# A change to a kernel

A Trainium2 kernel in raw Bass. Each change is traced through the code before it is run; then its result is given, and at the end why.

## The inputs

From the reference program:

~~~python
D_MODEL = 2048
BATCH = 1
SEQ = 512
DEPTH = 1
CHUNK = 64
WINDOW = 128
WIN_CHUNKS = WINDOW // CHUNK
HEAD_DIM = 64
ATTN_WIDTH = D_MODEL // 2
N_Q_HEADS = ATTN_WIDTH // HEAD_DIM
N_KV_HEADS = 2
Q_PER_KV = N_Q_HEADS // N_KV_HEADS
KV_WIDTH = N_KV_HEADS * HEAD_DIM
POOL_WIDTH = D_MODEL - ATTN_WIDTH
POOL_WINDOWS = (2, 4, 8, 16)
N_POOL_GROUPS = len(POOL_WINDOWS)
POOL_GROUP = POOL_WIDTH // N_POOL_GROUPS
MIX_WIDTH = ATTN_WIDTH + POOL_WIDTH
MIX_IN = ATTN_WIDTH + 2 * KV_WIDTH + POOL_WIDTH
N_MEM = 256
X_HEADS = 4
X_HEAD_DIM = 128
X_WIDTH = X_HEADS * X_HEAD_DIM
N_GROUPS = 4
EXPERTS_PER_GROUP = 8
N_EXPERTS = N_GROUPS * EXPERTS_PER_GROUP
TOP_K = 2
D_FF_EXPERT = D_MODEL // 4
MOE_BLOCK = 128
EPS = 1e-6
NEG_INF = -1e30
kernel_name = "hybrid_swa_pool_memxattn_hmoe"
_drawn_inputs = setup_inputs
def setup_inputs(seed: int = 0) -> dict:
    key = jax.random.key(seed)
    ks = jax.random.split(key, 25)
    f32 = jnp.float32
    nrm = lambda k, shape, scale: jax.random.normal(k, shape, f32) * scale
    gain = lambda k, shape: 1.0 + 0.02 * jax.random.normal(k, shape, f32)
    L = DEPTH
    return {
        "x": nrm(ks[0], (BATCH, SEQ, D_MODEL), 1.0),
        "mem": nrm(ks[1], (BATCH, N_MEM, D_MODEL), 1.0),
        "mix_norm_g": gain(ks[2], (L, D_MODEL)),
        "w_in": nrm(ks[3], (L, D_MODEL, MIX_IN), D_MODEL ** -0.5),
        "q_norm_g": gain(ks[4], (L, HEAD_DIM)),
        "k_norm_g": gain(ks[5], (L, HEAD_DIM)),
        "sink_logits": nrm(ks[6], (L, N_Q_HEADS), 0.5),
        "pool_w": nrm(ks[7], (L, N_POOL_GROUPS, POOL_GROUP, POOL_GROUP), POOL_GROUP ** -0.5),
        "pool_scale": gain(ks[8], (L, POOL_WIDTH)),
        "w_out": nrm(ks[9], (L, MIX_WIDTH, D_MODEL), MIX_WIDTH ** -0.5),
        "xattn_norm_g": gain(ks[10], (L, D_MODEL)),
        "mem_norm_g": gain(ks[11], (L, D_MODEL)),
        "xq_w": nrm(ks[12], (L, D_MODEL, X_WIDTH), D_MODEL ** -0.5),
        "xkv_w": nrm(ks[13], (L, D_MODEL, 2 * X_WIDTH), D_MODEL ** -0.5),
        "xq_norm_g": gain(ks[14], (L, X_HEAD_DIM)),
        "xk_norm_g": gain(ks[15], (L, X_HEAD_DIM)),
        "xo_w": nrm(ks[16], (L, X_WIDTH, D_MODEL), X_WIDTH ** -0.5),
        "ffn_norm_g": gain(ks[17], (L, D_MODEL)),
        "router_group_w": nrm(ks[18], (L, D_MODEL, N_GROUPS), D_MODEL ** -0.5),
        "router_group_b": nrm(ks[19], (L, N_GROUPS), 0.01),
        "router_expert_w": nrm(ks[20], (L, N_GROUPS, D_MODEL, EXPERTS_PER_GROUP), D_MODEL ** -0.5),
        "router_expert_b": nrm(ks[21], (L, N_GROUPS, EXPERTS_PER_GROUP), 0.01),
        "expert_w_gate": nrm(ks[22], (L, N_EXPERTS, D_MODEL, D_FF_EXPERT), D_MODEL ** -0.5),
        "expert_w_up": nrm(ks[23], (L, N_EXPERTS, D_MODEL, D_FF_EXPERT), D_MODEL ** -0.5),
        "expert_w_down": nrm(ks[24], (L, N_EXPERTS, D_FF_EXPERT, D_MODEL), D_FF_EXPERT ** -0.5),
    }
def setup_inputs(seed=0):
    import zlib
    import numpy as np
    out = dict(_drawn_inputs(seed))
    spreads = {}
    factors = {'mix_norm_g': 2.712,
     'q_norm_g': 6.319,
     'k_norm_g': 8.0,
     'sink_logits': 3.421,
     'xattn_norm_g': 8.0,
     'mem_norm_g': 5.878,
     'xq_norm_g': 5.533,
     'xk_norm_g': 8.0,
     'router_group_b': 32.384,
     'router_expert_b': 47.192,
     'ffn_norm_g': 8.0}
    for name, (base, spread) in spreads.items():
        noise = np.random.default_rng([zlib.crc32(name.encode()), seed]).standard_normal(out[name].shape)
        drawn = base * np.exp(spread * noise) if base else spread * noise
        out[name] = jnp.asarray(drawn.astype(out[name].dtype))
    for name, factor in factors.items():
        out[name] = (out[name] * factor).astype(out[name].dtype)
    return out
~~~

## The kernel

This version passes the check below. Parts that the changes do not touch are left out, as marked.

~~~python
from contextlib import ExitStack
import concourse.bass as bass
from concourse import mybir
P = 128
F32 = mybir.dt.float32
I32 = mybir.dt.int32
U32 = mybir.dt.uint32
ALU = mybir.AluOpType
ACT = mybir.ActivationFunctionType
AX = mybir.AxisListType.X
ds = bass.ds
D = 2048
S = 512
NT = S // P
KD = D // P
HD = 64
NH = 16
CHUNK = 64
WIN = 3 * CHUNK
QKV = 1280
NCT = 18
NM = 256
XW = 512
XH = 4
XD = 128
POOLT = 8
NG, EPG = 4, 8
# ... lines 28 to 32 left out
SLOTS = 64
# ... lines 34 to 42 left out
def hybrid_block(nc, x, mem, mix_norm_g, w_in, q_norm_g, k_norm_g, sink_logits, pool_w, pool_scale,
# ... lines 44 to 48 left out
    with ExitStack() as ctx:
        def sb(name, shape, dt=F32):
            return ctx.enter_context(nc.sbuf_tensor(name, shape, dt))
        def sem(name):
            return ctx.enter_context(nc.semaphore(name))
        ring = sb("weight_ring", [P, NSLOT * CHK])
        X = sb("residual", [P, NT, D])
        H = sb("transposed_acts", [P, KD, S])
        PB = sb("proj_buffer", [P, NCT * S])
        kx = sb("memory_keys_T", [P, XH, NM])
        vx = sb("memory_values", [P, NM // P, XW])
        ident = sb("identity", [P, P])
        ones = sb("ones", [P, P])
        blk = sb("head_blocks", [P, P])
# ... lines 63 to 68 stand in the diff
        sm = sb("softmax_stats", [P, 6, 8])
        cols = sb("slot_columns", [SLOTS, 4], I32)
        io = sb("ramp64", [P, 64])
        tok = sb("token_ids", [P, NT])
        ps = ctx.enter_context(nc.psum_tensor("ps", [P, 8, 512], F32))
        def slot(s):
            return ring[:, s * CHK:(s + 1) * CHK]
        hs = PB[:, 0:2 * D].rearrange("p (b d) -> p b d", b=2)
        proj = PB[:, :].rearrange("p (c s) -> p c s", s=S)
        qx = PB[:, 4096:6144].rearrange("p (h s) -> p h s", s=S)
        SX = PB[:, 6144:8192].rearrange("p (b n) -> p b n", b=2)
        sqx = PB[:, 6144:7168].rearrange("p (b n) -> p b n", b=2)
# ... lines 81 to 84 left out
        yidx = PB[0:SLOTS, 8960:8960 + TCOL].bitcast(I32)
        gate = PB[0:SLOTS, 9024:9024 + TCOL]
        meta = PB[0:1, 9088:9088 + NOVER + 1].bitcast(I32)
# ... lines 88 to 93 stand in the diff
        act_t = Hf[:, 2048:2048 + KF * SLOTS]
        sil = Hf[:, 2304:2304 + KF * SLOTS]
        gu = Hf[:, 2560:2560 + FF]
        scr = ring[:, NA * CHK:NSLOT * CHK]
        memx = scr[:, 0:4096].rearrange("p (t d) -> p t d", t=2)
        memT = scr[:, 4096:8192].rearrange("p (k m) -> p k m", m=NM)
        sqm = scr[:, 8192:9216]
        rtm = scr[:, 9216:10240]
        bias = scr[:, 0:3072].rearrange("p (h n) -> p h n", n=WIN)
# ... lines 103 to 106 left out
        kdup = scr[:, 10240:11392].rearrange("p (g n) -> p g n", g=2)
        vA = scr[:, 11392:11904].rearrange("p (t c) -> p t c", t=NT)
        sq = scr[:, 12416:13440].rearrange("p (b n) -> p b n", b=2)
        rt = scr[:, 13440:14464].rearrange("p (b n) -> p b n", b=2)
        vB = scr[:, 13440:14464].rearrange("p (e t c) -> p e t c", e=2, t=NT)
        wsum = scr[:, 14464:15520].rearrange("p (b n) -> p b n", b=2)
        vTp = scr[:, 15520:16096]
# ... lines 114 to 117 left out
        G_MIX, G_XAT, G_MEM, G_FFN = 0, KD, 2 * KD, 3 * KD
        G_POOL = 4 * KD
        G_Q, G_K, G_XQ, G_XK = (G_POOL + POOLT + j for j in range(4))
        landed = [sem(f"landed{s}") for s in range(NSLOT)]
        used = sem("chunks_used")
        mem_in = [sem("mem_in0"), sem("mem_in1")]
        x_in = sem("x_in")
        gain_in = sem("gain_in")
        small_in = sem("small_in")
        consts = sem("consts")
        eps_set = sem("eps_set")
        gain_turned = sem("gain_turned")
# ... lines 130 to 137 stand in the diff
        xk_sq = sem("xk_sq")
        xk_ss = sem("xk_ss")
# ... lines 140 to 142 left out
        q_sq = sem("q_sq")
        q_ss = sem("q_ss")
        q_root = sem("q_root")
        q_ready = sem("q_ready")
        q_recip = sem("q_recip")
        k_padded = sem("k_padded")
        k_ready = sem("k_ready")
        v_copied = sem("v_copied")
        v_turned = sem("v_turned")
        v_ready = sem("v_ready")
# ... lines 153 to 174 left out
        x_added = sem("x_added")
        router_in = sem("router_in")
        tri_ready = sem("tri_ready")
        xq_done = sem("xq_done")
        xq_sq = sem("xq_sq")
        xq_ss = sem("xq_ss")
# ... lines 181 to 191 left out
        logits_done = sem("logits_done")
# ... lines 193 to 216 left out
        stored = sem("stored")
# ... lines 218 to 221 left out
        w_in_v = w_in[0].rearrange("(k p) n -> p k n", p=P)
# ... lines 223 to 225 left out
        pool_v = pool_w[0].rearrange("g (k p) n -> p (g k) n", p=P)
        early = []
# ... lines 228 to 241 stand in the diff
                early.append((c, w_out_v[:, 4 * c:4 * c + 4, n * 512:(n + 1) * 512], 512))
        SEQ_XQ = len(early)
# ... lines 244 to 256 left out
        def chunk(n, width):
            return slot(early[n][0]).rearrange("p (k n) -> p k n", n=width)
        def chunk_landed(eng, n):
            eng.wait_ge(landed[early[n][0]], 16 * (loads_before[n] + 1))
# ... lines 261 to 297 left out
            return (j + 4) % NSLOT
        @block.sync
# ... lines 300 to 306 stand in the diff
                    sp.wait_ge(used, SEQ_POOL + 1)
                    sp.wait_ge(d_ready, 8)
# ... lines 309 to 312 left out
                if last:
                    sp.wait_ge(used, last[-1] + 1)
                sp.dma_start(slot(s).rearrange("p (k n) -> p k n", n=width), src).then_inc(landed[s], 16)
            for j in range(8, 12):
                s = expert_slot(j)
                sp.wait_ge(o_done, 28)
                sp.dma_start(slot(s).rearrange("p (k n) -> p k n", n=D), expert_chunk(0, j)).then_inc(landed[s], 16)
# ... lines 320 to 343 left out
        def _(pool):
            links = [0]
            def link(ins):
                links[0] += 1
                ins.then_inc(pool_link, 1)
                pool.wait_ge(pool_link, links[0])
# ... lines 350 to 413 left out
            pool.wait_ge(used, SEQ_POOL + 1)
# ... lines 415 to 417 left out
            for grp in range(NG):
                pool.dma_start(wr[:, :, NG + grp * EPG:NG + (grp + 1) * EPG],
# ... lines 420 to 426 stand in the diff
            pool.wait_ge(h_turned, 4 * 14)
            g.memset(hs[:, :, :], 0.0).then_inc(xs_clear, 1)
# ... lines 429 to 433 left out
            def scatter(b, par):
                wait_past(pool, scattered[par], b * 8 - 8 * par)
                g.tensor_copy(cols[:, 2 + par:3 + par], yidx[:, ds(b, 1)]).then_inc(idx_copied, 1)
# ... lines 437 to 479 left out
        def _(act):
            a = nc.scalar
            links = [0]
            def link(ins):
                links[0] += 1
                ins.then_inc(act_link, 1)
                act.wait_ge(act_link, links[0])
            grow = PB[0:NGR, 8192:8192 + P]
            for r0, v in ((G_MIX, mix_norm_g), (G_XAT, xattn_norm_g), (G_MEM, mem_norm_g), (G_FFN, ffn_norm_g),
                          (G_POOL, pool_scale)):
                act.dma_start(grow[r0:r0 + v.shape[1] // P, :], v[0].rearrange("(k p) -> k p", p=P)).then_inc(gain_in, 16)
            for r0, v in ((G_Q, q_norm_g), (G_K, k_norm_g)):
                for c in range(2):
# ... lines 493 to 518 stand in the diff
            for b in range(2):
# ... lines 520 to 558 stand in the diff
                    a.activation(Ssb[:, h, :], Ssb[:, h, :], ACT.Exp, bias=sm[:, 1, h:h + 1],
                                 accum_out=sm[:, 2, h:h + 1]).then_inc(exp_done, 1)
                a.activation(sm[:, 4, :], sm[:, 3, :], ACT.Exp).then_inc(exp_done, 1)
                act.wait_ge(used, SEQ_U + i + 1)
                a.activation(proj[:, 10 + i, :], ps[:, 4, :], ACT.Copy).then_inc(u_ready, 1)
                for j in (1, 3):
                    act.wait_ge(pt_turned, 4 * i + j + 1)
                    a.activation(PT[:, j, :], ps[:, j, 0:384], ACT.Copy).then_inc(pt_act, 1)
            for tt in range(NT):
                act.wait_ge(a_turned, 2 * tt + 2)
                b = 2 * (tt % 2) + 1
                a.activation(H[:, 4:8, tt * P:(tt + 1) * P], ps[:, b, :].rearrange("p (k n) -> p k n", n=P),
                             ACT.Copy).then_inc(aT_act, 1)
            for m in range(8):
# ... lines 573 to 589 stand in the diff
                a.activation(rtx[:, f % 2, :], ps[:, f, :], ACT.Sqrt, bias=eps[:, 0:1], scale=1.0 / XD
                             ).then_inc(xq_root, 1)
            act.wait_ge(qx_ready, XH)
            def xexps(t):
                act.wait_ge(xmax_done, t + 1)
                for h in range(XH):
                    c = (t % 2) * 4 + h
                    a.activation(SX[:, t % 2, h * NM:(h + 1) * NM],
                                 ps[:, 5 * (t % 2) + h // 2, (h % 2) * NM:(h % 2 + 1) * NM], ACT.Exp,
                                 bias=sm[:, 1, c:c + 1], scale=XD ** -0.5,
                                 accum_out=sm[:, 2, c:c + 1]).then_inc(xexp_done, 1)
            xexps(0)
            for t in range(NT):
                if t + 1 < NT:
# ... lines 604 to 612 stand in the diff
            a.activation(rq["et"], rq["dt"], ACT.Exp).then_inc(texp_done, 1)
            def block_act(b, par):
                act.wait_ge(used, b * 12 + (UE + 8))
                a.activation(gu, ps[:, 0, :], ACT.Copy).then_inc(gu_copied, 1)
# ... lines 617 to 620 left out
                act.wait_ge(used, b * 12 + (UE + 12))
                wait_past(act, scattered[par], b * 8 - 8 * par)
                a.activation(y4[0:SLOTS, par, 0:4:2, :], ps[0:SLOTS, 4:8:2, :], ACT.Copy,
                             scale=gate[:, ds(b, 1)]).then_inc(y_act, 1)
# ... lines 625 to 638 left out
        def _(dve):
            v = nc.vector
            links = [0]
            def link(ins):
                links[0] += 1
                ins.then_inc(dve_link, 1)
# ... lines 645 to 664 stand in the diff
                v.scalar_tensor_tensor(out=kx[:, 2 * b:2 * b + 2, :].rearrange("p h n -> p (h n)"),
# ... lines 666 to 673 stand in the diff
                link(v.tensor_scalar(ramp[:, lv, :], cnt16, w, None, ALU.min))
                link(v.reciprocal(ramp[:, lv, :], ramp[:, lv, :]))
                r = v.tensor_scalar(ramp[:, lv, :], ramp[:, lv, :], w, None, ALU.mult)
# ... lines 677 to 707 stand in the diff
                    dve.wait_ge(bias_built, 2)
                    dve.wait_ge(small_in, 48)
                if i == 2:
                    dve.wait_ge(bias_reset, 2 + NH)
                for n, j in enumerate((0, 2, 1, 3)):
                    dve.wait_ge(scores_done, 4 * i + n + 1)
                    v.scalar_tensor_tensor(out=Ssb[:, 2 * j:2 * j + 2, :],
                                           in0=ps[:, j, 0:2 * WIN].rearrange("p (h n) -> p h n", n=WIN),
                                           scalar=HD ** -0.5, in1=bias[:, 8 * g + 2 * j:8 * g + 2 * j + 2, :],
                                           op0=ALU.mult, op1=ALU.add).then_inc(scores_read, 1)
                dve.wait_ge(scores_read, 4 * i + 4)
                link(v.tensor_reduce(sm[:, 0, :], Ssb[:, :, :], AX, ALU.max))
                sinks = sink[:, 8 * g:8 * g + 8].rearrange("p (a b) -> p b a", b=2)
                smv = sm[:, :, :].rearrange("p r (b a) -> p r b a", b=2)
# ... lines 722 to 727 stand in the diff
                for j in (0, 2):
                    dve.wait_ge(pt_turned, 4 * i + j + 1)
                    v.tensor_copy(PT[:, j, :], ps[:, j, 0:384]).then_inc(pt_dve, 1)
                dve.wait_ge(pv_done, i + 1)
                v.tensor_tensor(a_rows[:, t, g * 512:(g + 1) * 512].rearrange("p (a b d) -> p b a d", b=2, d=HD),
                                ps[:, 5, :].rearrange("p (b a d) -> p b a d", b=2, d=HD),
                                wide(smv[:, 5].unsqueeze(3), P, 2, 4, HD), ALU.mult).then_inc(a_ready, 1)
            for tt in range(NT):
                dve.wait_ge(a_turned, 2 * tt + 1)
                v.tensor_copy(H[:, 0:4, tt * P:(tt + 1) * P],
                              ps[:, 2 * (tt % 2), :].rearrange("p (k n) -> p k n", n=P)).then_inc(aT_dve, 1)
            def add_out(n, par, cross):
                for t in range(NT):
# ... lines 741 to 743 left out
                        dve.wait_ge(o_done, n * 3 + (t + 1))
                    else:
# ... lines 746 to 760 stand in the diff
                v.scalar_tensor_tensor(out=qx[:, f, :], in0=ps[:, 4 + f, :], scalar=gT[:, G_XQ:G_XQ + 1],
                                       in1=rtx[:, f % 2, :], op0=ALU.mult, op1=ALU.mult).then_inc(qx_ready, 1)
            def xmax(t):
# ... lines 764 to 768 left out
                v.tensor_scalar(sm[:, 1, c], sm[:, 0, c], -(XD ** -0.5), None, ALU.mult).then_inc(xmax_done, 1)
            def xnorm(t):
# ... lines 771 to 774 left out
                v.tensor_tensor(sx, sx, wide(sm[:, 5, c].unsqueeze(2), P, XH, NM), ALU.mult).then_inc(xp_ready, 1)
# ... lines 776 to 788 left out
            with dve.Fori(0, 2) as it:
                n = it * 2
# ... lines 791 to 797 stand in the diff
                                 wide(rbias[:, :].unsqueeze(1), P, NT, NCOL), ALU.add))
            LG = r["L"][:, :, 0:NG]
            LE = r["L"][:, :, NG:NCOL].rearrange("p t (g e) -> p t g e", e=EPG)
# ... lines 801 to 811 left out
            v.tensor_tensor(r["gs"], LG, wide(r["gm"].unsqueeze(2), P, NT, NG), ALU.subtract).then_inc(gmax_done, 1)
# ... lines 813 to 922 left out
            for t in range(NT):
                dve.wait_ge(y_in[t], 16)
                link(v.tensor_tensor(X[:, t, :], X[:, t, :], scr[:, t * 2 * D:t * 2 * D + D], ALU.add))
                v.tensor_tensor(X[:, t, :], X[:, t, :], scr[:, t * 2 * D + D:(t + 1) * 2 * D],
                                ALU.add).then_inc(sum_ready, 1)
        @block.tensor
        def _(pe):
            mm, turn = nc.tensor.matmul, nc.tensor.transpose
# ... lines 931 to 946 stand in the diff
                chunk_landed(pe, n)
                w = chunk(n, XW)
                for kk in range(4):
                    k = 4 * c + kk
                    for f in range(XH):
                        ins = mm(ps[:, 4 + f // 2, (f % 2) * NM:(f % 2 + 1) * NM], w[:, kk, f * P:(f + 1) * P],
                                 memT[:, k, :], start=(k == 0 and f % 2 == 0), stop=(k == KD - 1),
                                 skip_group_check=True)
                ins.then_inc(used, 1)
            for c in range(4):
# ... lines 957 to 966 left out
                ins.then_inc(used, 1)
                if c == 0:
                    pe.wait_ge(xk_sq, 2)
                    for b in range(2):
                        mm(ps[:, b, :], ones[:, :], sqm[:, b * 512:(b + 1) * 512], start=True, stop=True
# ... lines 972 to 978 stand in the diff
            def col_tile(s, bank):
                w = slot(s).rearrange("p (k n) -> p k n", n=P)
# ... lines 981 to 1016 stand in the diff
                    hp = slice(m // 4 * HD, (m // 4 + 1) * HD)
                    for at, n, col in WINDOW[m % 2]:
                        ins = mm(ps[:, m // 2, (m % 2) * WIN + at:(m % 2) * WIN + at + n],
                                 proj[hp, 4 * g + m % 4, t * P:(t + 1) * P],
                                 kdup[hp, g, t * P + col:t * P + col + n], start=True, stop=True,
# ... lines 1022 to 1027 stand in the diff
                w = chunk(SEQ_U + i, P)
                for k in range(KD):
                    ins = mm(ps[:, 4, :], w[:, k, :], H[:, k, :], start=(k == 0), stop=(k == KD - 1))
                ins.then_inc(used, 1)
                pe.wait_ge(exp_done, 9 * i + 9)
                for j in range(4):
# ... lines 1034 to 1039 stand in the diff
                        pe.wait_ge(a_ready, i)
                    for e in range(2):
                        o = ps[:, 5, (2 * j + e) * HD:(2 * j + e + 1) * HD]
# ... lines 1043 to 1073 left out
            with pe.Fori(0, 2) as it:
                n = it * 2
                for par in range(2):
                    if par == 1:
                        pe.wait_ge(x_added, n * 4 + 1)
                    for c in range(4):
                        pe.wait_ge(landed[c], n * 16 + 16 * (loads_before[SEQ_OUT + c] + 1 + par))
                        w = slot(c).rearrange("p (k n) -> p k n", n=512)
                        for t in range(NT):
                            for kk in range(4):
                                k = 4 * c + kk
                                ins = mm(ps[:, 4 * par + t, :], H[:, k, t * P:(t + 1) * P], w[:, kk, :],
                                         start=(k == 0), stop=(k == KD - 1))
                            if c == 3 and t < 3:
# ... lines 1088 to 1113 stand in the diff
                for h in range(XH):
                    ins = mm(ps[:, 5 * (t % 2) + h // 2, (h % 2) * NM:(h % 2 + 1) * NM], qx[:, h, t * P:(t + 1) * P],
                             kx[:, h, :], start=True, stop=True, skip_group_check=True)
# ... lines 1117 to 1150 left out
            with pe.Fori(0, 2) as it:
                n = it * 2
                for par in range(2):
                    if par == 1:
                        pe.wait_ge(x_added, n * 4 + 16)
                    for t in range(NT):
                        for c in range(4):
                            ins = mm(ps[:, 4 * par + t, :], H[:, c, t * P:(t + 1) * P],
                                     slot(early[SEQ_XO + c][0])[:, ds(n * 512 + par * 512, 512)],
# ... lines 1160 to 1175 stand in the diff
                for s in range(min(t + 1, NT)):
                    ins = mm(ps[:, 5, t * NE:(t + 1) * NE], tri if s == t else ones[:, :], rq["M"][:, s, :],
# ... lines 1178 to 1252 left out
def kernel(**inputs):
# ... lines 1254 to 1259 left out
    for name in _INS:
        a = _np.ascontiguousarray(inputs[name])
        arrays[f"in_{name}_dram"] = a
        args.append(nc.dram_tensor(f"in_{name}_dram", a.shape, _mybir.dt.from_np(a.dtype), kind="ExternalInput").ap())
    for i, (shape, dtype) in enumerate(_OUTS):
        dt = _mybir.dt.from_np(_np.dtype(dtype))
        args.append(nc.dram_tensor(f"out_{i}_dram", shape, dt, kind="ExternalOutput").ap())
# ... lines 1267 to 1270 left out
~~~

## The check

Each version is built for the chip and then run in the instruction-level simulator with its race detector on. The run must end, and the outputs must be finite and agree with the reference within bounds. A version can fail by a data race, a semaphore race, a deadlock, NaN or inf, wrong values, a read of memory that it has not written, or a refusal by the build. The simulator fills memory that was never written with NaN and refuses most reads of bytes that still belong to an earlier tile.

## Change 1, to the kernel above

~~~diff
--- before.py
+++ after.py
@@ -63,6 +63,7 @@
         NGR = 4 * KD + POOLT + 4
         gT = sb("gains_T", [P, NGR])
         stat = sb("norm_stats", [P, 3, 14])
+        psq = sb("square_parts", [P, 2, NT, 4])
         eps = sb("eps", [P, 1])
         sink = sb("sink", [P, NH])
         rbias = sb("router_bias", [P, NCOL])
@@ -88,6 +89,7 @@
         y = PB[:, 4096:8192].rearrange("p (b d) -> p b d", b=2)
         y4 = PB[:, 4096:8192].rearrange("p (b n c) -> p b n c", b=2, c=512)
         guT = ps[:, 1, :].rearrange("p (f n) -> p f n", n=P)
+        dg = PB[:, 7936:8192].rearrange("p (b n) -> p b n", b=2)
         Hf = H[:, :, :].rearrange("p k s -> p (k s)")
         PTX = Hf[:, 4 * S:4 * S + 1024]
         xsT = Hf[:, 0:2 * KD * SLOTS].rearrange("p (b k n) -> p b k n", b=2, n=SLOTS)
@@ -130,8 +132,10 @@
         gains = sem("gains")
         ssq_done = sem("ssq_done")
         root_done = sem("root_done")
+        parts_done = sem("square_parts_done")
         rstd_done = sem("rstd_done")
-        h_ready = sem("h_ready")
+        diag_ready = sem("diag_ready")
+        rows_ready = sem("rows_ready")
         h_turned = sem("h_turned")
         hT_ready = sem("hT_ready")
         hn_stored = [sem("hn_stored0"), sem("hn_stored1")]
@@ -228,14 +232,14 @@
         for half in range(2):
             for c in range(4):
                 early.append((c, xkv_v[:, 4 * c:4 * c + 4, half * XW:(half + 1) * XW], XW))
-        SEQ_Q = len(early)
-        for ct in range(NCT):
-            early.append((ct % 4 if ct < 8 else [0, 1][ct - 8] if ct < 10 else 2 + ct % 2,
-                          w_in_v[:, :, ct * P:(ct + 1) * P], P))
-        SEQ_K = SEQ_Q + 8
-        SEQ_U = SEQ_K + 2
+        SEQ_K = len(early)
+        SEQ_Q = SEQ_K + 1
+        SEQ_V = SEQ_Q + 8
+        SEQ_U = SEQ_V + 1
+        for ct, s in [(8, 2)] + [(ct, ct % 4) for ct in range(8)] + [(9, 0)] + [(ct, 2 + ct % 2) for ct in range(10, NCT)]:
+            early.append((s, w_in_v[:, :, ct * P:(ct + 1) * P], P))
         SEQ_POOL = len(early)
-        early.append((0, pool_v, 256))
+        early.append((1, pool_v, 256))
         SEQ_OUT = len(early)
         for n in range(4):
             for c in range(4):
@@ -300,7 +304,11 @@
         def _(sp):
             for t in range(2):
                 sp.dma_start(memx[:, t, :], mem[0, t * P:(t + 1) * P, :]).then_inc(mem_in[t], 16)
+            sp.wait_ge(gain_in, 16 * 11)
             for n, (s, src, width) in enumerate(early):
+                if n == 4:
+                    for t in range(NT):
+                        sp.dma_start(X[:, t, :], x[0, t * P:(t + 1) * P, :]).then_inc(x_in, 16)
                 if n == SEQ_OUT + 4:
                     sp.wait_ge(aT_act, 4)
                     sp.wait_ge(aT_dve, 4)
@@ -420,7 +428,7 @@
                                router_expert_w[0, grp].rearrange("(k p) e -> p k e", p=P)).then_inc(router_in, 16)
             pool.dma_start(wr[:, :, 0:NG], router_group_w[0].rearrange("(k p) e -> p k e", p=P)).then_inc(router_in, 16)
             for t in range(NT):
-                pool.wait_ge(h_ready, 10 + t + 1)
+                pool.wait_ge(rows_ready, t + 1)
                 pool.dma_start(hn_dram[t * P:(t + 1) * P, :], hs[:, t % 2, :]).then_inc(hn_stored[t % 2], 16)
             for b in range(2):
                 pool.wait_ge(hn_stored[b], 32)
@@ -493,26 +501,31 @@
                     act.dma_start(grow[r0:r0 + 1, c * HD:(c + 1) * HD], v[0:1, :]).then_inc(gain_in, 16)
             for r0, v in ((G_XQ, xq_norm_g), (G_XK, xk_norm_g)):
                 act.dma_start(grow[r0:r0 + 1, :], v[0:1, :]).then_inc(gain_in, 16)
-            act.dma_start(X[:, :, :], x[0].rearrange("(t p) d -> p t d", p=P)).then_inc(x_in, 16)
             act.dma_start(sink[:, :], sink_logits[0:1, :].broadcast_to([P, NH])).then_inc(small_in, 16)
             act.dma_start(rbias[:, 0:NG], router_group_b[0:1, :].broadcast_to([P, NG])).then_inc(small_in, 16)
             act.dma_start(rbias[:, NG:NCOL], router_expert_b.rearrange("l g e -> l (g e)").broadcast_to([P, NE])
                           ).then_inc(small_in, 16)
             act.wait_ge(eps_set, 1)
-            def norm_tile(T, par, src, first=False, stored=None):
-                if not first:
-                    act.wait_ge(h_turned, 4 * T - 4)
-                if stored is not None:
-                    act.wait_ge(hn_stored[par], stored)
-                a.activation(hs[:, par, :], src, ACT.Square, accum_out=stat[:, 0, ds(T, 1)]).then_inc(ssq_done, 1)
+            def root_of(T):
                 act.wait_ge(ssq_done, T + 1)
-                a.activation(stat[:, 1, ds(T, 1)], stat[:, 0, ds(T, 1)], ACT.Sqrt, bias=eps[:, 0:1],
+                a.activation(stat[:, 1, T:T + 1], stat[:, 0, T:T + 1], ACT.Sqrt, bias=eps[:, 0:1],
                              scale=1.0 / D).then_inc(root_done, 1)
-                act.wait_ge(rstd_done, T + 1)
-                a.activation(hs[:, par, :], src, ACT.Copy, scale=stat[:, 2, ds(T, 1)]).then_inc(h_ready, 1)
+            def square_sum(T, src):
+                a.activation(hs[:, T % 2, :], src, ACT.Square, accum_out=stat[:, 0, T:T + 1]).then_inc(ssq_done, 1)
+            def square_parts(stage):
+                with act.Fori(0, 4) as n:
+                    for t in range(NT):
+                        act.wait_ge(x_added, n * 4 + (16 * stage + t + 1))
+                        a.activation(hs[:, 0, t * 512:(t + 1) * 512], X[:, t, ds(n * 512, 512)], ACT.Square,
+                                     accum_out=psq[:, stage, t, ds(n, 1)]).then_inc(parts_done, 1)
             for t in range(2):
                 act.wait_ge(mem_in[t], 16)
-                norm_tile(t, t, memx[:, t, :], first=True)
+                square_sum(t, memx[:, t, :])
+                root_of(t)
+            for t in range(NT):
+                act.wait_ge(x_in, 16 * NT if t == 3 else 16 * (t + 1))
+                square_sum(2 + t, X[:, t, :])
+                root_of(2 + t)
             act.wait_ge(used, 4)
             for b in range(2):
                 a.activation(sqm[:, b * 512:(b + 1) * 512], ps[:, 4 + b, :], ACT.Square).then_inc(xk_sq, 1)
@@ -520,39 +533,30 @@
                 act.wait_ge(xk_ss, b + 1)
                 a.activation(rtm[:, b * 512:(b + 1) * 512], ps[:, b, :], ACT.Sqrt, bias=eps[:, 0:1],
                              scale=1.0 / XD).then_inc(xk_root, 1)
-            act.wait_ge(x_in, 16)
-            act.wait_ge(xk_ss, 2)
-            for t in range(NT):
-                norm_tile(2 + t, t % 2, X[:, t, :])
             act.wait_ge(used, 8)
             for m in range(2):
                 a.activation(vx[:, m, :], ps[:, 6 + m, :], ACT.Copy).then_inc(vx_ready, 1)
-            def squares(n, s, b, first=False):
-                act.wait_ge(used, n + (SEQ_Q + 1))
-                if not first:
-                    act.wait_ge(q_ss, n - 1)
-                a.activation(sq[:, b, :], ps[:, 4 + s, :], ACT.Square).then_inc(q_sq, 1)
-            def root(n, s, b):
+            def squares(n, bank, b):
+                act.wait_ge(used, n + (SEQ_K + 1))
+                a.activation(sq[:, b, :], ps[:, bank, :], ACT.Square).then_inc(q_sq, 1)
+            def root(n, bank, b):
                 act.wait_ge(q_ss, n + 1)
-                a.activation(rt[:, b, :], ps[:, s, :], ACT.Sqrt, bias=eps[:, 0:1], scale=1.0 / HD).then_inc(q_root, 1)
+                a.activation(rt[:, b, :], ps[:, bank, :], ACT.Sqrt, bias=eps[:, 0:1], scale=1.0 / HD).then_inc(q_root, 1)
             act.wait_ge(bias_built, 2)
             act.wait_ge(kx_ready, 2)
+            squares(0, 7, 0)
+            root(0, 3, 0)
             with act.Fori(0, 2) as it:
                 n = it * 4
                 for s in range(4):
-                    squares(n + s, s, s % 2, first=s < 2)
-                    if s >= 1:
-                        act.wait_ge(q_ready, n + s)
-                    root(n + s, s, s % 2)
-                act.wait_ge(q_ready, n + 3)
-            act.wait_ge(q_ss, 8)
-            squares(8, 0, 0)
-            act.wait_ge(q_ready, 8)
-            root(8, 0, 0)
-            act.wait_ge(used, SEQ_K + 2)
+                    act.wait_ge(q_ss, n + (s + 1))
+                    squares(n + (s + 1), 4 + s, (s + 1) % 2)
+                    act.wait_ge(q_ready, n + (s + 1))
+                    root(n + (s + 1), s, (s + 1) % 2)
+            act.wait_ge(used, SEQ_V + 1)
             a.activation(vTp[:, CHUNK:CHUNK + S], ps[:, 5, :], ACT.Copy).then_inc(v_copied, 1)
             act.wait_ge(v_turned, 2)
-            a.activation(vA[:, :, :], ps[:, 2, :].rearrange("p (t c) -> p t c", t=NT), ACT.Copy).then_inc(v_ready, 1)
+            a.activation(vA[:, :, :], ps[:, 6, :].rearrange("p (t c) -> p t c", t=NT), ACT.Copy).then_inc(v_ready, 1)
             for i in range(8):
                 act.wait_ge(max_done, 2 * i + 2)
                 for h in range(8):
@@ -573,17 +577,14 @@
                 act.wait_ge(*((pool_done, m + 1) if m < 7 else (used, SEQ_POOL + 1)))
                 a.activation(H[:, 8 + m, :], ps[:, 4 + m % 4, :], ACT.Copy,
                              scale=gT[:, G_POOL + m:G_POOL + m + 1]).then_inc(pT_ready, 1)
-            act.wait_ge(x_added, 16)
-            with act.Fori(0, NT // 2) as it:
-                t = it * 2
-                for q in range(2):
-                    norm_tile(6 + q + t, q, X[:, ds(t + q, 1), :].rearrange("p a d -> p (a d)"))
+            square_parts(0)
+            for t in range(NT):
+                root_of(6 + t)
             for f in range(XH):
                 act.wait_ge(*((xq_done, f + 1) if f < 3 else (used, SEQ_XQ + 4)))
                 if f >= 2:
                     act.wait_ge(xq_ss, f - 1)
                 a.activation(sqx[:, f % 2, :], ps[:, 4 + f, :], ACT.Square).then_inc(xq_sq, 1)
-            for f in range(XH):
                 act.wait_ge(xq_ss, f + 1)
                 if f >= 2:
                     act.wait_ge(qx_ready, f - 1)
@@ -604,9 +605,14 @@
                     xexps(t + 1)
                 act.wait_ge(xp_turned, 2 * t + 1)
                 a.activation(PTX[:, 0:512], ps[:, 2, :], ACT.Copy).then_inc(xpt_act, 1)
-            act.wait_ge(x_added, 32)
-            for t in range(NT):
-                norm_tile(10 + t, t % 2, X[:, t, :], stored=16 if t >= 2 else None)
+            square_parts(1)
+            for t in range(NT):
+                root_of(10 + t)
+            for t in range(NT):
+                act.wait_ge(rstd_done, 10 + t + 1)
+                if t >= 2:
+                    act.wait_ge(hn_stored[t % 2], 16)
+                a.activation(hs[:, t % 2, :], X[:, t, :], ACT.Copy, scale=stat[:, 2, 10 + t:11 + t]).then_inc(rows_ready, 1)
             act.wait_ge(gmax_done, 1)
             a.activation(rq["eg"], rq["gs"], ACT.Exp).then_inc(gexp_done, 1)
             act.wait_ge(top_done, 1)
@@ -645,20 +651,34 @@
                 dve.wait_ge(dve_link, links[0])
             def wide(ap, *shape):
                 return ap.broadcast_to(list(shape))
-            def norm_tile(T, dstT, at, gcol):
+            def scale_of(T):
                 dve.wait_ge(root_done, T + 1)
-                v.reciprocal(stat[:, 2, ds(T, 1)], stat[:, 1, ds(T, 1)]).then_inc(rstd_done, 1)
+                v.reciprocal(stat[:, 2, T:T + 1], stat[:, 1, T:T + 1]).then_inc(rstd_done, 1)
+                dve.wait_ge(rstd_done, T + 1)
+                if T >= 2:
+                    dve.wait_ge(h_turned, 4 * T - 4)
+                v.tensor_scalar(dg[:, T % 2, :], ident[:, :], stat[:, 2, T:T + 1], None, ALU.mult).then_inc(diag_ready, 1)
+            def sum_parts(T, stage):
+                dve.wait_ge(parts_done, 16 * stage + 12 + (T - 6) % 4 + 1)
+                v.tensor_reduce(stat[:, 0, T:T + 1], psq[:, stage, (T - 6) % 4, :], AX, ALU.add).then_inc(ssq_done, 1)
+            def turned(T, dstT, at, gcol):
                 for b in range(4):
                     dve.wait_ge(h_turned, T * 4 + b + 1)
-                    v.tensor_tensor(dstT[:, 4 * b:4 * b + 4, ds(at, P)],
+                    v.tensor_tensor(dstT[:, 4 * b:4 * b + 4, at:at + P],
                                     ps[:, b, :].rearrange("p (k n) -> p k n", n=P),
                                     wide(gT[:, gcol + 4 * b:gcol + 4 * b + 4].unsqueeze(2), P, 4, P),
                                     ALU.mult).then_inc(hT_ready, 1)
+            def norm_tiles(T0, count, dstT, gcol):
+                for t in range(min(2, count)):
+                    scale_of(T0 + t)
+                for t in range(count):
+                    turned(T0 + t, dstT, t * P, gcol)
+                    if t + 2 < count:
+                        scale_of(T0 + t + 2)
             dve.wait_ge(gain_turned, 1)
             v.tensor_copy(gT[:, :], ps[:, 7, 0:NGR]).then_inc(gains, 1)
             dve.wait_ge(gains, 1)
-            for t in range(2):
-                norm_tile(t, memT, t * P, G_MEM)
+            norm_tiles(0, 2, memT, G_MEM)
             for b in range(2):
                 dve.wait_ge(xk_root, b + 1)
                 link(v.reciprocal(rtm[:, b * 512:(b + 1) * 512], rtm[:, b * 512:(b + 1) * 512]))
@@ -666,8 +686,7 @@
                                        in0=ps[:, 4 + b, :], scalar=gT[:, G_XK:G_XK + 1],
                                        in1=rtm[:, b * 512:(b + 1) * 512],
                                        op0=ALU.mult, op1=ALU.mult).then_inc(kx_ready, 1)
-            for t in range(NT):
-                norm_tile(2 + t, H, t * P, G_MIX)
+            norm_tiles(2, NT, H, G_MIX)
             dve.wait_ge(ramp_in, 1)
             for lv in range(4):
                 w = float(2 ** (lv + 1))
@@ -677,31 +696,33 @@
                 if lv < 3:
                     link(r)
             r.then_inc(ramp_ready, 1)
-            with dve.Fori(0, 2) as it:
-                n = it * 4
-                for s in range(4):
-                    dve.wait_ge(q_root, n + (s + 1))
-                    v.reciprocal(rt[:, s % 2, :], rt[:, s % 2, :]).then_inc(q_recip, 1)
-                    dve.wait_ge(q_recip, n + (s + 1))
-                    v.scalar_tensor_tensor(out=proj[:, ds(n + s, 1), :].rearrange("p a n -> p (a n)"),
-                                           in0=ps[:, 4 + s, :], scalar=gT[:, G_Q:G_Q + 1], in1=rt[:, s % 2, :],
-                                           op0=ALU.mult, op1=ALU.mult).then_inc(q_ready, 1)
-            dve.wait_ge(q_root, 9)
+            dve.wait_ge(q_root, 1)
             link(v.reciprocal(rt[:, 0, :], rt[:, 0, :]))
             dve.wait_ge(k_padded, 2)
             for g in range(2):
                 half = slice(g * HD, (g + 1) * HD)
-                link(v.scalar_tensor_tensor(out=kdup[half, g, CHUNK:CHUNK + S], in0=ps[half, 4, :],
-                                            scalar=gT[half, G_K:G_K + 1], in1=rt[half, 0, :],
-                                            op0=ALU.mult, op1=ALU.mult))
+                ins = v.scalar_tensor_tensor(out=kdup[half, g, CHUNK:CHUNK + S], in0=ps[half, 7, :],
+                                             scalar=gT[half, G_K:G_K + 1], in1=rt[half, 0, :],
+                                             op0=ALU.mult, op1=ALU.mult)
+                if g == 0:
+                    link(ins)
+            ins.then_inc(q_ready, 1)
+            dve.wait_ge(q_ready, 1)
             for g in range(2):
                 v.tensor_copy(kdup[(1 - g) * HD:(2 - g) * HD, g, CHUNK:CHUNK + S],
                               kdup[g * HD:(g + 1) * HD, g, CHUNK:CHUNK + S]).then_inc(k_ready, 1)
+            with dve.Fori(0, 2) as it:
+                n = it * 4
+                for s in range(4):
+                    b = (s + 1) % 2
+                    dve.wait_ge(q_root, n + (s + 2))
+                    v.reciprocal(rt[:, b, :], rt[:, b, :]).then_inc(q_recip, 1)
+                    dve.wait_ge(q_recip, n + (s + 1))
+                    v.scalar_tensor_tensor(out=proj[:, ds(n + s, 1), :].rearrange("p a n -> p (a n)"),
+                                           in0=ps[:, 4 + s, :], scalar=gT[:, G_Q:G_Q + 1], in1=rt[:, b, :],
+                                           op0=ALU.mult, op1=ALU.mult).then_inc(q_ready, 1)
+            dve.wait_ge(q_ready, 9)
             link(v.memset(vB[:, :, :, :], 0.0))
-            dve.wait_ge(v_turned, 2)
-            for g in range(2):
-                v.tensor_copy(vB[g * HD:(g + 1) * HD, g, :, :],
-                              ps[0:HD, 3, :].rearrange("p (t c) -> p t c", t=NT)).then_inc(v_ready, 1)
             for i in range(8):
                 t, g = i // 2, i % 2
                 if i == 0:
@@ -722,6 +743,11 @@
                 link(v.tensor_tensor(smv[:, 0], smv[:, 0], sinks, ALU.max))
                 v.tensor_scalar(sm[:, 1, :], sm[:, 0, :], -1.0, None, ALU.mult).then_inc(max_done, 1)
                 v.tensor_tensor(smv[:, 3], sinks, smv[:, 0], ALU.subtract).then_inc(max_done, 1)
+                if i == 0:
+                    dve.wait_ge(v_turned, 2)
+                    for g_ in range(2):
+                        v.tensor_copy(vB[g_ * HD:(g_ + 1) * HD, g_, :, :],
+                                      ps[0:HD, 7, :].rearrange("p (t c) -> p t c", t=NT)).then_inc(v_ready, 1)
                 dve.wait_ge(exp_done, 9 * i + 9)
                 link(v.tensor_tensor(sm[:, 5, :], sm[:, 2, :], sm[:, 4, :], ALU.add))
                 link(v.reciprocal(sm[:, 5, :], sm[:, 5, :]))
@@ -746,15 +772,14 @@
                         dve.wait_ge(used, n * 4 + (SEQ_OUT + 4))
                     xs_ = X[:, t, ds(n * 512, 512)]
                     v.tensor_tensor(xs_, ps[:, 4 * par + t, :], xs_, ALU.add).then_inc(x_added, 1)
-            dve.wait_ge(x_in, 16)
+            dve.wait_ge(x_in, 16 * NT)
             with dve.Fori(0, 2) as it:
                 n = it * 2
                 for par in range(2):
                     add_out(n + par, par, False)
-            with dve.Fori(0, NT // 2) as it:
-                t = it * 2
-                for q in range(2):
-                    norm_tile(t + (6 + q), H, t * P + q * P, G_XAT)
+            for t in range(NT):
+                sum_parts(6 + t, 0)
+            norm_tiles(6, NT, H, G_XAT)
             for f in range(XH):
                 dve.wait_ge(xq_root, f + 1)
                 link(v.reciprocal(rtx[:, f % 2, :], rtx[:, f % 2, :]))
@@ -791,7 +816,8 @@
                 for par in range(2):
                     add_out(n + par, par, True)
             for t in range(NT):
-                norm_tile(10 + t, H, t * P, G_FFN)
+                sum_parts(10 + t, 1)
+            norm_tiles(10, NT, H, G_FFN)
             r = rq
             dve.wait_ge(logits_done, 1)
             link(v.tensor_tensor(r["L"], ps[:, 4, 0:NT * NCOL].rearrange("p (t c) -> p t c", c=NCOL),
@@ -931,16 +957,17 @@
             pe.wait_ge(consts, 6)
             pe.wait_ge(gain_in, 16 * 11)
             turn(ps[:, 7, 0:NGR], PB[0:NGR, 8192:8192 + P], ident[0:NGR, 0:NGR]).then_inc(gain_turned, 1)
-            def norm_tile(T, par, first=False):
-                pe.wait_ge(h_ready, T + 1)
+            def norm_tile(T, src):
+                pe.wait_ge(diag_ready, T + 1)
                 for b in range(4):
-                    if not first:
+                    if T > 0:
                         pe.wait_ge(hT_ready, T * 4 + (b - 3))
                     for k in range(4 * b, 4 * b + 4):
-                        ins = turn(ps[:, b, (k % 4) * P:(k % 4 + 1) * P], hs[:, par, k * P:(k + 1) * P], ident[:, :])
+                        ins = mm(ps[:, b, (k % 4) * P:(k % 4 + 1) * P], src[:, k * P:(k + 1) * P], dg[:, T % 2, :],
+                                 start=True, stop=True, skip_group_check=True)
                     ins.then_inc(h_turned, 1)
-            norm_tile(0, 0, first=True)
-            norm_tile(1, 1)
+            norm_tile(0, memx[:, 0, :])
+            norm_tile(1, memx[:, 1, :])
             pe.wait_ge(hT_ready, 8)
             for c in range(4):
                 n = c
@@ -972,7 +999,7 @@
                            ).then_inc(xk_ss, 1)
             pe.wait_ge(xk_root, 2)
             for t in range(NT):
-                norm_tile(2 + t, t % 2)
+                norm_tile(2 + t, X[:, t, :])
             pe.wait_ge(hT_ready, 24)
             pe.wait_ge(kx_ready, 2)
             pe.wait_ge(vx_ready, 2)
@@ -981,36 +1008,30 @@
                 for k in range(KD):
                     ins = mm(ps[:, bank, :], w[:, k, :], H[:, k, :], start=(k == 0), stop=(k == KD - 1))
                 ins.then_inc(used, 1)
-            def head_sums(n, s):
+            def head_sums(n, bank, b):
                 pe.wait_ge(q_sq, n + 1)
-                mm(ps[:, s, :], blk[:, :], sq[:, s % 2, :], start=True, stop=True).then_inc(q_ss, 1)
+                mm(ps[:, bank, :], blk[:, :], sq[:, b, :], start=True, stop=True).then_inc(q_ss, 1)
+            chunk_landed(pe, SEQ_K)
+            col_tile(2, 7)
             with pe.Fori(0, 2) as it:
                 n = it * 4
                 for s in range(4):
                     pe.wait_ge(landed[s], n * 4 + 16 * (loads_before[SEQ_Q + s] + 1))
-                    if s == 3:
+                    if s >= 2:
                         pe.wait_ge(q_ready, n + 1)
                     col_tile(s, 4 + s)
-                    if s > 0:
-                        head_sums(n + (s - 1), s - 1)
-                head_sums(n + 3, 3)
+                    head_sums(n + s, (s - 1) % 4, s % 2)
                 pe.wait_ge(q_ready, n + 3)
-            for c in range(2):
-                chunk_landed(pe, SEQ_K + c)
-                col_tile(early[SEQ_K + c][0], 4 + c)
-                if c == 1:
-                    head_sums(8, 0)
-            pe.wait_ge(v_copied, 1)
+            chunk_landed(pe, SEQ_V)
+            w = chunk(SEQ_V, P)
+            for k in range(KD):
+                ins = mm(ps[:, 5, :], w[:, k, :], H[:, k, :], start=(k == 0), stop=(k == KD - 1))
+                if k == 3:
+                    head_sums(8, 3, 0)
+            ins.then_inc(used, 1)
+            pe.wait_ge(q_ready, 9)
             pe.wait_ge(k_padded, 2)
-            pe.wait_ge(q_ready, 8)
-            for t in range(NT):
-                ins = turn(ps[:, 2, t * P:(t + 1) * P], vTp[:, t * P:(t + 1) * P], ident[:, :])
-            ins.then_inc(v_turned, 1)
-            for t in range(NT):
-                ins = turn(ps[0:CHUNK, 3, t * P:(t + 1) * P], vTp[:, t * P + P:t * P + P + CHUNK], ident[:, :])
-            ins.then_inc(v_turned, 1)
             pe.wait_ge(k_ready, 2)
-            pe.wait_ge(v_ready, 3)
             for i in range(8):
                 t, g = i // 2, i % 2
                 for m in (0, 4, 1, 5, 2, 6, 3, 7):
@@ -1022,6 +1043,14 @@
                                  skip_group_check=True)
                     if m % 2 == 1:
                         ins.then_inc(scores_done, 1)
+                if i == 0:
+                    pe.wait_ge(v_copied, 1)
+                    for tt in range(NT):
+                        ins = turn(ps[:, 6, tt * P:(tt + 1) * P], vTp[:, tt * P:(tt + 1) * P], ident[:, :])
+                    ins.then_inc(v_turned, 1)
+                    for tt in range(NT):
+                        ins = turn(ps[0:CHUNK, 7, tt * P:(tt + 1) * P], vTp[:, tt * P + P:tt * P + P + CHUNK], ident[:, :])
+                    ins.then_inc(v_turned, 1)
                 chunk_landed(pe, SEQ_U + i)
                 if i > 0:
                     pe.wait_ge(u_ready, i)
@@ -1034,6 +1063,8 @@
                     for n in range(3):
                         ins = turn(ps[:, j, n * P:(n + 1) * P], Spair[:, j, n * P:(n + 1) * P], ident[:, :])
                     ins.then_inc(pt_turned, 1)
+                if i == 0:
+                    pe.wait_ge(v_ready, 3)
                 for j in range(4):
                     pe.wait_ge(pt_dve if j % 2 == 0 else pt_act, 2 * i + j // 2 + 1)
                     if j == 0 and i > 0:
@@ -1088,26 +1119,27 @@
                                 ins.then_inc(o_done, 1)
                         ins.then_inc(used, 1)
                 pe.wait_ge(x_added, n * 4 + 4)
-            pe.wait_ge(x_added, 16)
-            with pe.Fori(0, NT // 2) as it:
-                t = it * 2
-                for q in range(2):
-                    norm_tile(t + (6 + q), q)
-            pe.wait_ge(hT_ready, 40)
-            for c in range(4):
-                chunk_landed(pe, SEQ_XQ + c)
-                w = chunk(SEQ_XQ + c, XW)
-                for kk in range(4):
-                    k = 4 * c + kk
-                    for f in range(XH):
+            for t in range(NT):
+                norm_tile(6 + t, X[:, t, :])
+            for f in range(XH):
+                for c in range(4):
+                    if f == 0:
+                        chunk_landed(pe, SEQ_XQ + c)
+                        pe.wait_ge(hT_ready, 36 + c + 1)
+                    w = chunk(SEQ_XQ + c, XW)
+                    for kk in range(4):
+                        k = 4 * c + kk
                         ins = mm(ps[:, 4 + f, :], w[:, kk, f * P:(f + 1) * P], H[:, k, :],
                                  start=(k == 0), stop=(k == KD - 1))
-                        if k == KD - 1 and f < 3:
-                            ins.then_inc(xq_done, 1)
-                ins.then_inc(used, 1)
-            for f in range(XH):
-                pe.wait_ge(xq_sq, f + 1)
-                mm(ps[:, f, :], ones[:, :], sqx[:, f % 2, :], start=True, stop=True).then_inc(xq_ss, 1)
+                    if c == 0 and f > 0:
+                        pe.wait_ge(xq_sq, f)
+                        mm(ps[:, f - 1, :], ones[:, :], sqx[:, (f - 1) % 2, :], start=True, stop=True).then_inc(xq_ss, 1)
+                    if f == XH - 1:
+                        ins.then_inc(used, 1)
+                if f < XH - 1:
+                    ins.then_inc(xq_done, 1)
+            pe.wait_ge(xq_sq, XH)
+            mm(ps[:, XH - 1, :], ones[:, :], sqx[:, (XH - 1) % 2, :], start=True, stop=True).then_inc(xq_ss, 1)
             def xscores(t):
                 if t >= 2:
                     pe.wait_ge(xexp_done, 4 * t - 4)
@@ -1160,16 +1192,20 @@
                                      start=(c == 0), stop=(c == 3))
                         ins.then_inc(o_done, 1)
                 pe.wait_ge(x_added, n * 4 + 20)
-            pe.wait_ge(x_added, 32)
-            for t in range(NT):
-                norm_tile(10 + t, t % 2)
-            pe.wait_ge(router_in, 16 * (NG + 1))
-            for t in range(NT):
+            def logits(t):
                 pe.wait_ge(hT_ready, 40 + 4 * t + 4)
                 for k in range(KD):
                     ins = mm(ps[:, 4, t * NCOL:(t + 1) * NCOL], H[:, k, t * P:(t + 1) * P], wr[:, k, :],
                              start=(k == 0), stop=(k == KD - 1), skip_group_check=True)
-            ins.then_inc(logits_done, 1)
+                return ins
+            for t in range(NT):
+                norm_tile(10 + t, X[:, t, :])
+                if t == 0:
+                    pe.wait_ge(router_in, 16 * (NG + 1))
+                    pe.wait_ge(x_added, 32)
+                else:
+                    logits(t - 1)
+            logits(NT - 1).then_inc(logits_done, 1)
             pe.wait_ge(tri_ready, 1)
             pe.wait_ge(picks, 1)
             for t in range(NT + 1):
~~~

### Trace

1. Hunks in order.
 - `psq` is new in SBUF; `dg` is a view of PB columns 7936:8192, two 128-column slots.
 - `h_ready` goes; `parts_done`, `diag_ready` and `rows_ready` come.
 - `early` is reordered: K in slot 2, eight Q tiles, V in slot 0, U tiles, pool in slot 1.
 - sync waits for `gain_in`, and at `n == 4` issues four X loads on `x_in`.
 - gpsimd's hn store waits `rows_ready`.
 - ACT loses the single X load; it gains `square_sum`, `root_of`, `square_parts`, new Q/K banks and the row copy.
 - DVE gains `scale_of`, `sum_parts` and `turned`; K precedes Q; the vB copy moves after the first softmax max.
 - PE transposes by matmul against `dg`; V turns go to banks 6 and 7; XQ runs f-outer; `logits` interleaves with the norm tiles.

2. Growth and operands. `psq` adds 2*4*4*4 = 128 bytes per partition, and `dg` adds none. Each norm matmul has stationary `src[:, k*P:(k+1)*P]` and moving `dg`, both [128,128] in SBUF, with output in one bank. The product is src.T @ diag(rstd), the scaled transpose. `ident` must exist before DVE reads it: DVE first waits `gain_turned`, and PE emits that after `consts, 6`. This place closes.

3. Is a `dg` slot overwritten while PE reads it? T=2 waits `h_turned` 4, all four groups of T=0. T=3 waits 8, and T=13 waits 48, the end of T=11. `norm_tiles` issues scale T+2 after `turned(T)`, so PE never needs a diagonal that is queued behind its own tile. Columns 7936:8192 also belong to proj tile 15 and to SX. Tile 15 is written after the mix norm, and T=6 follows the `x_added` work; SX is written after XQ, and T=10 follows the second projection. The order holds.

4. Q/K pipeline. K is index 0: bank 7, sq slot 0, and head sums by `(s - 1) % 4` = 3 at s=0. ACT has `squares(0, 7, 0)` and `root(0, 3, 0)`; these agree. Index 1 is bank 4, slot 1, sum bank 0. Index 4, at n=4 s=0, sums to bank 3 from slot 0, matching the ACT call with n=0, s=3. Index 8 is bank 7, slot 0, sum bank 3, matching `head_sums(8, 3, 0)`.

5. Could PE overwrite a Q bank before DVE has read it? On the second trip bank 4 needs Q0, which is `q_ready` 2; the first trip ended with `q_ready` 3. Bank 5 needs 3, which is met. Bank 6 needs 4 and bank 7 needs 5; the `s >= 2` wait is n+1 = 5. V in bank 5 needs Q5, count 7, and the second trip ends at 7. On the first trip s=2 waits for `q_ready` 1, and head sum 0 was issued at s=0, so no cycle appears. Closed.

6. V turns. Bank 7 last held Q7, `q_ready` 9, which PE waits for before the scores; bank 6 held Q6, count 8. DVE computes the i=0 max first, then waits `v_turned` 2. PE emits the turns right after the i=0 scores, before `exp_done`. PE waits `v_ready` 3 before the first use: one ACT and two DVE increments, all needed. No loop is formed.

7. Partial sums of squares. In `square_parts`, n=0 t=0 waits `x_added` 1; n=3 t=3 waits 16; stage 1 ends at 32. `add_out` increments t-major within each n, so the counts match. `sum_parts(6,0)` waits 13 and `sum_parts(9,0)` waits 16; stage 1 uses 29 to 32. For tile t, count 12+t+1 covers all four n. The scratch `hs[:, 0, t*512...]` is overwritten every trip by ACT itself with no reader; the Trainium skill's PSUM page calls the ScalarE queue strict FIFO, and the values are discarded. Whether the detector objects to such a rewrite is not decided by the printed lines.

8. Rows and logits. `rows_ready` t+1 precedes each store; t=2 and t=3 wait `hn_stored[t % 2]` 16, with one increment of 16 outstanding per semaphore. The memset waits on both stores at 32. `logits(t-1)` waits for its own `hT_ready`, and bank 4 is protected by `x_added` 32 before the first logits. XQ waits 36+c+1, reaching 40 by c=3. These hold.

9. The X loads. Sync runs
`sp.dma_start(X[:, t, :], x[0, t * P:(t + 1) * P, :]).then_inc(x_in, 16)`
four times with no wait between. ACT runs
`act.wait_ge(x_in, 16 * NT if t == 3 else 16 * (t + 1))`,
so the thresholds are 16, 32, 48 and 64. Can 16 be met by something other than the first load's completion?

10. Each [128, 2048] load spans 128 partitions, so k = 16 and each of 16 engines posts one +1. The Trainium skill's DMA page says completion is not FIFO per issuing engine, and that two DMAs in flight on one semaphore can let a wait pass early because the later one fills the count. Here ten engines finishing load 0 and six of them finishing load 1 already give 16, with six shares of X[:, 0, :] still missing. The same holds at 32 and 48; only 64 is exact.

11. Does another wait cover t=0, 1, 2? Before them ACT waits on `mem_in`, `ssq_done` and `eps_set`, none tied to X. PE reads X through `diag_ready`, which descends from the same early ACT wait. The `dve.wait_ge(x_in, 16 * NT)` comes much later. The removed version had one load and one threshold of 16, which was exact. Elsewhere the kernel gives concurrent loads separate semaphores (`mem_in[t]`, `landed[s]`, `y_in[t]`) or waits for the total (`gain_in` 16*11, `small_in` 48). Nothing closes the question.

12. Weighing. Buffers, banks and counts elsewhere are consistent. The one fault is the intermediate thresholds on `x_in` with four loads in flight; it sits in straight-line code near the start and does not depend on data. The read of X before landing is its consequence, but the wait that different increments can meet is the primary form. The forecast is a semaphore race.

Verdict before the run: it fails with a semaphore race (chance of passing: 14 in 100).

### Result

The version failed with a semaphore race.

~~~text
SemaphoreRace: Activation (I-935) waits for semaphore $115 x_in >= 16, which can be met by SP (I-59) (incremented it to 16) and also by SP (I-62) (incremented it to 64): on hardware the wait may pass after either.
~~~

## Trying a fix

Steps 9 to 12 found this fault. Activation (I-935) is the wait for x_in >= 16; the message lets SP (I-59), raising $115 to 16, or SP (I-62), raising it to 64, meet it. Each load needs its own semaphore, preserving tile-wise starts; every printed use follows.

~~~diff
--- before.py
+++ after.py
@@ -124,5 +124,5 @@
         used = sem("chunks_used")
         mem_in = [sem("mem_in0"), sem("mem_in1")]
-        x_in = sem("x_in")
+        x_in = [sem(f"x_in{t}") for t in range(NT)]
         gain_in = sem("gain_in")
         small_in = sem("small_in")
@@ -309,5 +309,5 @@
                 if n == 4:
                     for t in range(NT):
-                        sp.dma_start(X[:, t, :], x[0, t * P:(t + 1) * P, :]).then_inc(x_in, 16)
+                        sp.dma_start(X[:, t, :], x[0, t * P:(t + 1) * P, :]).then_inc(x_in[t], 16)
                 if n == SEQ_OUT + 4:
                     sp.wait_ge(aT_act, 4)
@@ -524,5 +524,5 @@
                 root_of(t)
             for t in range(NT):
-                act.wait_ge(x_in, 16 * NT if t == 3 else 16 * (t + 1))
+                act.wait_ge(x_in[t], 16)
                 square_sum(2 + t, X[:, t, :])
                 root_of(2 + t)
@@ -773,5 +773,6 @@
                     xs_ = X[:, t, ds(n * 512, 512)]
                     v.tensor_tensor(xs_, ps[:, 4 * par + t, :], xs_, ALU.add).then_inc(x_added, 1)
-            dve.wait_ge(x_in, 16 * NT)
+            for t in range(NT):
+                dve.wait_ge(x_in[t], 16)
             with dve.Fori(0, 2) as it:
                 n = it * 2
~~~

Each x_in semaphore receives one increment of 16 from one load, so neither ACT's wait nor DVE's can be met by another load. Three more semaphores are needed, likely within the 256 on the core, of which some are reserved. The remaining risk is a fault that the first one hid: square_parts rewrites its hs scratch on later trips without waiting for parts_done, and the rewritten banks and dg slots have not yet been checked by a run. The odds still favour passing. Chance of passing: 72 in 100.

The patched version failed with a data race.

~~~text
RaceCondition: Single-core race (core 0)
WRITE(proj_buffer) without proper synchronization with prior op WRITE(proj_buffer) which is Activation instruction #161, but this WRITE is only synchronized with Activation instructions through #160.
Prior Instruction I-1191 : ACT Activation out=[dt.float32@proj_buffer_set:[[9216, 128], [1, 512]], dt.float32@square_parts_set:R[Activation_tmp_1189][[32, 128], [1, 1]]] in=[dt.float32@residual_set:R[Activation_tmp_1187][[8192, 128], [1, 512]], 0, 1, 0] func=ActivationFunctionType.Square  update:S[square_parts_done]++1
Current Instruction I-1191 : ACT Activation out=[dt.float32@proj_buffer_set:[[9216, 128], [1, 512]], dt.float32@square_parts_set:R[Activation_tmp_1189][[32, 128], [1, 1]]] in=[dt.float32@residual_set:R[Activation_tmp_1187][[8192, 128], [1, 512]], 0, 1, 0] func=ActivationFunctionType.Square  update:S[square_parts_done]++1
~~~

### A second try, on top of the first

The run shows the first fault gone; a fault that it hid now shows. Prior and current instruction are both I-1191, the ACT Square in square_parts, on successive trips of act.Fori(0, 4). Its output hs[:, 0, t * 512:(t + 1) * 512] depends on t alone, so tile t rewrites the same 512 columns. Its previous write is Activation instruction #161, while the current one is synchronized only through #160. The x_added wait orders DVE's work, and no wait counts parts_done; the change's added loop set this off. Discarded values remain writes, so step 7's appeal to the FIFO queue supplied no completion. Before trip n, 16 * stage + 4 * n squares must be complete. One wait per trip supplies that, without serialising the four disjoint slices.

~~~diff
--- before.py
+++ after.py
@@ -515,4 +515,5 @@
             def square_parts(stage):
                 with act.Fori(0, 4) as n:
+                    act.wait_ge(parts_done, n * 4 + 16 * stage)
                     for t in range(NT):
                         act.wait_ge(x_added, n * 4 + (16 * stage + t + 1))
~~~

At each trip the wait counts exactly the squares already issued: 0, 4, 8, 12 in stage 0 and 16 to 28 in stage 1. It therefore closes every rewrite, cannot deadlock on later work, and later increments are ordered after it. DVE's counts do not change. The first threshold is zero and should pass at once. Remaining risk lies in faults further on, such as the XQ banks, the row copies or the logits, whose printed waits appear consistent. Chance of passing: 83 in 100.

The patched version passed the check.

The pass confirms both waits together under the simulator; the patched version was not run on a chip. The patch cures both reported faults and keeps the tile-wise loads. Its new wait adds a little order: each slice waits for all four squares of the previous trip, where its own earlier square would be enough. The second try's "no wait counts parts_done" holds for ACT only: DVE's `sum_parts` does wait on `parts_done`, but after all the trips, so it orders no rewrite between them. "Each load needs its own semaphore" is too strong: sync waiting between loads would also do, at the cost of their overlap.

## Why change 1 failed

DMAs in flight together may finish in any order, so a partial total on a shared semaphore names no particular load. The rule is in the first message and in the Trainium skill's DMA page. Before the change one load and one threshold of 16 protected these lines.

A chip could compute wrong values: that page says a later DMA's early engine completions can fill the count before the earlier one has landed, so ACT could square stale rows of `X[:, 0, :]`.

The second rule, borne out by the second run, is that the check wants a completed wait or an explicit drain between two ACT writes of the same bytes, even though one engine makes both and even for values that nobody reads. It does not reach every engine's writes: PE's accumulating matmuls write one bank again and again with no wait between them, and pass. Before the change, ACT waited for its square's `ssq_done` and for `rstd_done` before it wrote the same half of `hs` again. Since both scratch writes come from ACT's in-order queue and their values are discarded, no wrong value on a chip is shown to follow from this rewrite.

The trace in hindsight. The forecast of a semaphore race was right. Steps 9 to 11 decided it, and step 10's example is sound: ten increments from load 0 and six from load 1 make 16, and leave six shares of load 0 missing. The counts in step 7 recount correctly: `sum_parts` waits 13 to 16 and 29 to 32.

Step 7 left one doubt open, whether the detector objects to ACT rewriting its square scratch. The first message did not settle it, since it concerns `x_in` alone; the second run did, and the detector objects. Step 12's "The one fault" was therefore too narrow: a second one stood behind it. The patched version passes with a wait on `parts_done` at the head of each trip.

To carry over. When one load is split into several DMAs on one semaphore, check each wait below the full total: with the loads in flight together, only the total identifies what has landed. When a loop on ACT reuses a scratch, also look for a wait between its writes, even though one engine makes them all.
